# A change to a kernel

A Trainium2 kernel in Tile. Each change is traced through the code before it is run; then its result is given, and at the end why.

## The inputs

From the reference program:

~~~python
D_MODEL = 1024
BATCH = 1
SEQ = 256
DEPTH = 2
CHUNK = 64
D_A = 512
CONV_A_WIDTH = 31
D_B = 512
POOL_WINDOWS = (2, 4, 8, 16)
POOL_GROUPS = len(POOL_WINDOWS)
POOL_GROUP_DIM = D_B // POOL_GROUPS
D_MIX_EVEN = D_A + D_B
IN_EVEN = 2 * D_A + D_B
D_C = 512
CONV_C_WIDTH = 3
D_D = 512
SGU_BLOCK = 128
SGU_HEADS = 4
SGU_HEAD_DIM = D_D // SGU_HEADS
D_MIX_ODD = D_C + D_D
IN_ODD = 3 * D_C + 2 * D_D
D_FF_DENSE = 2816
N_EXPERTS = 8
TOP_K = 2
D_FF_EXPERT = 3584
ALPHA = (2 * DEPTH) ** 0.25
BETA = (8 * DEPTH) ** -0.25
LN_EPS = 1e-5
N_EVEN = (DEPTH + 1) // 2
N_ODD = DEPTH // 2
kernel_name = "hybrid_conv_pool_shortconv_sgu_moe_deepnorm"
~~~

The reference program's inputs, by name, type and shape:

~~~text
x: float32 [1, 256, 1024]
even_w_in: float32 [1, 1024, 1536]
even_conv_a_w: float32 [1, 31, 512]
even_conv_a_b: float32 [1, 512]
even_norm_a_g: float32 [1, 512]
even_norm_a_b: float32 [1, 512]
even_pool_w: float32 [1, 4, 128, 128]
even_pool_scale: float32 [1, 512]
even_w_out: float32 [1, 1024, 1024]
even_ln1_g: float32 [1, 1024]
even_ln1_b: float32 [1, 1024]
even_ffn_w_gate: float32 [1, 1024, 2816]
even_ffn_w_up: float32 [1, 1024, 2816]
even_ffn_w_down: float32 [1, 2816, 1024]
even_ln2_g: float32 [1, 1024]
even_ln2_b: float32 [1, 1024]
odd_w_in: float32 [1, 1024, 2560]
odd_conv_c_w: float32 [1, 3, 512]
odd_sgu_norm_g: float32 [1, 512]
odd_sgu_norm_b: float32 [1, 512]
odd_sgu_w: float32 [1, 4, 128, 128]
odd_sgu_b: float32 [1, 4, 128]
odd_w_out: float32 [1, 1024, 1024]
odd_ln1_g: float32 [1, 1024]
odd_ln1_b: float32 [1, 1024]
odd_router: float32 [1, 1024, 8]
odd_moe_w_gate: float32 [1, 8, 1024, 3584]
odd_moe_w_up: float32 [1, 8, 1024, 3584]
odd_moe_w_down: float32 [1, 8, 3584, 1024]
odd_ln2_g: float32 [1, 1024]
odd_ln2_b: float32 [1, 1024]
~~~

## The kernel

This version passes the check below. Parts that the changes do not touch are left out, as marked.

~~~python
from collections import deque
from contextlib import ExitStack
import concourse.bass as bass
import concourse.tile as tile
from concourse import mybir
from concourse._compat import with_exitstack
F32 = mybir.dt.float32
F32R = mybir.dt.float32r
I32 = mybir.dt.int32
U32 = mybir.dt.uint32
AF = mybir.ActivationFunctionType
OP = mybir.AluOpType
AX = mybir.AxisListType
PSUM = bass.MemoryType.PSUM
P = 128
T = 256
D = 1024
DB = D // P
FF = 2816
FE = 3584
# ... lines 21 to 34 left out
LAST_CUT = 2
AHEAD = {"ft": (0, 50), "fd": (15, 24), "fa": (2, 18), "fc": (3, 48), "fe": (7, 52), "fb": (8, 80), "f0": (9, 18), "f1": (10, 60)}
TAIL, TAIL_HI, TAIL_LO = 12, 2, 1
RANK_AT = 3
FILL = (5, 2, 5, 4)
PUMPS = (9, 9, 10, 6, 10)
PLAIN_B, PLAIN_Y = 0, 1
HOLD_AT, HOLD_FF = 2, 9
CUT_FF, CUT_GATE = 3, 6
FIRST_CUT = 1
WARM = (6, 0, 0)
# ... lines 46 to 52 stand in the diff
        self.tiles = tiles
    def __getitem__(self, at):
        p, k, f = at
        if isinstance(k, int):
            return self.tiles[k // 4][p, k % 4, f]
        q = k.start // 4
        return self.tiles[q][p, k.start - 4 * q:k.stop - 4 * q, f]
@with_exitstack
def tile_trunk(ctx: ExitStack, tc: tile.TileContext, a: dict, out: bass.AP, caps=CAPS, starts=STARTS,
               stop=None, dump=None):
    nc = tc.nc
    te, ve, se, pe_, sy = nc.tensor, nc.vector, nc.scalar, nc.gpsimd, nc.sync
    ctx.enter_context(tc.manual_schedule())
    consts = ctx.enter_context(tc.tile_pool(name="consts", bufs=1))
# ... lines 67 to 72 left out
    fx = ctx.enter_context(tc.tile_pool(name="fx", bufs=1, side="right"))
# ... lines 74 to 76 left out
    def bank(tag="mm"):
        return psum.tile([P, 512], F32, name=tag, tag=tag)
    def mm(o, lhsT, rhs, start, stop):
        te.matmul(o, lhsT, rhs, start=start, stop=stop)
# ... lines 81 to 83 left out
    def cols_chunk(w, c0):
        chunks.append((lambda: w[:, c0:c0 + 256].rearrange("(k p) f -> p k f", p=P), DB, 256))
# ... lines 86 to 89 left out
    def raw_half(n):
        c, h = divmod(n, 2)
        src, k, f = chunks[c]
        if c not in raws:
            tag = ahead.get(c, "raw")
            raws[c] = slot_pools[tag[:2]].tile([P, k, f], F32, name="raw", tag=tag)
# ... lines 96 to 104 left out
        return raws[c][:, :, h * P:(h + 1) * P] if k == DB else raws[c][:, h * k // 2:(h + 1) * k // 2, :]
    spare = []
    made = {"hi": 0, "lo": 0}
    plain = set()
    def prep(hi_to, lo_to):
        hi_to, lo_to = (min(v, 2 * len(chunks) - 1) for v in (hi_to, lo_to))
        while made["hi"] <= hi_to:
# ... lines 112 to 114 left out
            if n not in his and n not in plain:
                his[n] = hip.tile(list(r.shape), F32R, name="whi")
                se.activation(his[n], r, AF.Copy)
        while made["lo"] <= lo_to:
            n = made["lo"]
            made["lo"] += 1
            if n not in los and n not in plain:
                r = raw_half(n)
                los[n] = lop.tile(list(r.shape), F32R, name="wlo")
                ve.tensor_tensor(los[n], r, his[n].bitcast(F32), op=OP.subtract)
    def spare_half():
        if not spare:
            two = rawp.tile([P, 2, D], F32R, name="held", tag="raw")
            spare.extend((two[:, 0, :], two[:, 1, :]))
        return spare.pop(0)
    def hold(n):
        r = raw_half(n)
        for d in (his, los):
            if n not in d:
                d[n] = spare_half().rearrange("p (k f) -> p k f", k=r.shape[1])
                if d is his:
                    se.activation(his[n], r, AF.Copy)
                else:
                    ve.tensor_tensor(los[n], r, his[n].bitcast(F32), op=OP.subtract)
    def use(count=1):
# ... lines 140 to 181 left out
    NFB = FE // 512
    held_by = {"raw": [-1] * 8}
    held_by.update({tag: [-2] for tag in AHEAD})
    for c in range(max(c1 for _, c1 in AHEAD.values())):
        tag = min((v[0], t) for t, v in held_by.items() if t == "raw" or AHEAD[t][0] <= c < AHEAD[t][1])[1]
        held_by[tag] = held_by[tag][1:] + [c]
        if tag != "raw":
            ahead[n_moe // 2 + c] = tag
    passes = [[(p, n - n0) for p, n0 in starts if 0 <= n - n0 < NFB] for n in range(max(n0 for _, n0 in starts) + NFB)]
    plan = []
    for n, g in enumerate(passes):
        gate = [("g", p, f) for p, f in g]
        up = [("u", p, f) for p, f in g]
        dn = [("d", p, f) for p, f in passes[n - 1]] if n else []
        plan += gate + (dn + up if len(g) > 1 else up + dn)
    plan += [("d", p, f) for p, f in passes[-1]]
# ... lines 198 to 207 stand in the diff
    if len(passes[-1]) == 1 and caps[last] < P:
        plan.insert(len(plan) - 2, plan.pop(len(plan) - 5))
    def expert(p, w, r0, nr, c0, ncol):
        def src():
            if p and p not in eid_reg:
                eid_reg[p] = sy.value_load(ctli[0:1, p:p + 1], min_val=0, max_val=NE - 1)
            if p == 0:
                v = w[0, r0:r0 + nr, c0:c0 + ncol]
            else:
                v = w[bass.ds(eid_reg[p], 1), r0:r0 + nr, c0:c0 + ncol].rearrange("o r f -> (o r) f")
            return v.rearrange("(k p) f -> p k f", p=P)
# ... lines 219 to 225 stand in the diff
            else:
                expert(p, mg if what == "g" else mu, h * 512, 512, f * 512, 512)
    def stay_warm(n, w, m=None):
        m = w[:, 0:512] if m is None else m
        b = bank("acc") if n else None
        for _ in range(n):
            mm(b[:, :m.shape[1]], w[:, 0:P], m, True, True)
    ev = ctx.enter_context(ExitStack())
    evp = ev.enter_context(tc.tile_pool(name="evp", bufs=1))
    lrow = evp.tile([48, P], F32, name="lrow")
# ... lines 236 to 238 left out
    warm = consts.tile([P, 1], F32)
    pe_.memset(warm, 0.0)
    se.activation(warm, warm, AF.Sigmoid)
# ... lines 242 to 245 left out
    ones = consts.tile([P, P], F32)
    ve.memset(ones, 1.0)
    ident = consts.tile([P, P], F32)
    ve.memset(ident, 1.0)
    pe_.affine_select(ident, ident, pattern=[[1, P]], compare_op=OP.is_equal, fill=0.0, base=0,
                      channel_multiplier=-1)
    stay_warm(WARM[0], ones, ones)
    upper = consts.tile([P, P], F32)
    pe_.affine_select(upper, ones, pattern=[[1, P]], compare_op=OP.is_gt, fill=0.0, base=0,
                      channel_multiplier=-1)
    def bcast(src, n):
        return bass.AP(tensor=src.tensor, offset=src.offset, ap=[[0, P], [1, n]])
    def row_bcast(pool, src, n, name, tag=None):
        t = pool.tile([P, n], F32, name=name, tag=tag or name)
        pe_.dma_start(t, bcast(src, n))
# ... lines 261 to 267 left out
    def load_vecs():
        b = bank()
        te.transpose(b[:, 0:28], vrow, ident[:28, :28])
        te.transpose(b[:, 128:252], crow, ident[:124, :124])
        se.activation(vecs, b[:, 0:28], AF.Copy)
        se.activation(convw, b[:, 128:252], AF.Copy)
    def load_gains():
        b = bank("acc")
        te.transpose(b[:, 0:48], lrow, ident[:48, :48])
        se.activation(lnv, b[:, 0:48], AF.Copy)
    def split_T(src, dst, t):
        for q in range(2):
            b = bank()
            for k in range(4):
                te.transpose(b[:, k * P:(k + 1) * P], src[:, (4 * q + k) * P:(4 * q + k + 1) * P], ident)
# ... lines 283 to 285 left out
    def gained_T(dst, t, q, ln):
        bs = [bank("acc" if t else "mm") for _ in range(2)]
        for k in range(4):
            c = 4 * q + k
            o = bs[k // 2][:, k % 2 * P:(k % 2 + 1) * P]
            if t in quick:
                mm(o, X[:, t, c * P:(c + 1) * P], quick[t][0], True, True)
            else:
                te.transpose(o, X[:, t, c * P:(c + 1) * P], ident)
        for k in range(4):
            c = 4 * q + k
            o = bs[k // 2][:, k % 2 * P:(k % 2 + 1) * P]
            g, b = (lnv[:, 16 * LNS.index(ln) + i + c:][:, :1] for i in (0, 8))
            if k < 2:
                se.activation(dst[:, k, :], o, AF.Identity, scale=g, bias=b)
            else:
                ve.tensor_scalar(dst[:, k, :], o, g, b, op0=OP.mult, op1=OP.add)
    def turn_split(dst, ln):
        cs = {}
        def turn(t, q, part):
            h = dst[:, 4 * q:4 * q + 4, t * P:(t + 1) * P]
            if part == 0:
                cs[t, q] = evac[0][:, 512 * q:512 * (q + 1)].rearrange("p (k f) -> p k f", k=4)
                gained_T(cs[t, q], t, q, ln)
                se.activation(h, cs[t, q], AF.Copy)
# ... lines 311 to 314 left out
    def ws_tile(w, xT, b=None, t=None):
        wh, wl = w
        if b is None:
            b = bank()
        o, ol = b, b[:, :T]
        if t is not None:
            o = ol = b.rearrange("p (s u f) -> p s u f", s=2, u=2)[:, :, t, :]
        for k in range(DB):
            x_, xl = xT[:, k, :], xT[:, k, :T]
            if t is not None:
                x_ = xl = x_.rearrange("p (s u f) -> p s u f", s=2, u=2)[:, :, t, :]
            if k < DB - 1:
                mm(o, wh[:, k, :], x_, k == 0, False)
                mm(ol, wl[:, k, :], xl, False, False)
            else:
                mm(ol, wl[:, k, :], xl, False, False)
                mm(o, wh[:, k, :], x_, False, True)
        return b
    evac = []
    def combine(b, o=None):
        c = evac[0][:, 1024 + T * (evac[1] % 2):][:, 0:T]
        se.activation(c, b[:, T:], AF.Copy)
        if o is None:
            o = evac[0][:, T * (evac[1] % 4):][:, 0:T]
        evac[1] += 1
        ve.tensor_tensor(o, b[:, :T], c, op=OP.add)
        return o
    def wm(o, lh, ll, wh, wl, start, stop):
        mm(o, lh, wh, start, False)
        mm(o, ll, wh, False, False)
        mm(o, lh, wl, False, stop)
    def split(dst_hi, dst_lo, y, scale=None):
        if scale is None:
            se.activation(dst_hi, y, AF.Copy)
            ve.tensor_tensor(dst_lo, y, dst_hi.bitcast(F32), op=OP.subtract)
        else:
            se.activation(dst_hi, y, AF.Copy, scale=scale)
            ve.scalar_tensor_tensor(dst_lo, y, scale, dst_hi.bitcast(F32), op0=OP.mult, op1=OP.subtract)
    def rstd_of(v):
        n = v.shape[1]
# ... lines 355 to 365 left out
        ve.tensor_scalar(e, v, EPS, None, op0=OP.add)
        ve.tensor_scalar(y.bitcast(I32), e.bitcast(I32), -0.5, float(RSQRT_SEED), op0=OP.mult, op1=OP.add)
        h = [new("ln_h") for _ in range(2)]
# ... lines 369 to 371 left out
        ve.scalar_tensor_tensor(t, u, 5.0 / 3.0, u, op0=OP.add, op1=OP.mult)
        ve.scalar_tensor_tensor(z, t, 1.25, y, op0=OP.add, op1=OP.mult)
        ve.scalar_tensor_tensor(r, times(z, h[1]), 2.25, z, op0=OP.add, op1=OP.mult)
# ... lines 375 to 379 left out
    def half(h):
        return slice(h * 512, (h + 1) * 512)
    def stats(parts):
        st = small.tile([P, len(parts), 6], F32, name="ln_st")
        for i, s in enumerate(parts):
            ve.bn_stats(st[:, i, :], s)
        return aggregate(st)
    def residual(xres, acc, t, h, st):
        s = slice(h * 512, (h + 1) * 512)
        ve.scalar_tensor_tensor(xres[:, t, s], xres[:, t, s], ALPHA, acc, op0=OP.mult, op1=OP.add)
        ve.bn_stats(st[:, h, :], xres[:, t, s])
    quick = {}
    def unit(t, st, fast):
# ... lines 393 to 396 left out
        if fast:
            ve.tensor_scalar(off, mv[:, 0:1], -1.0, None, op0=OP.mult)
            for h in range(2):
                s = slice(h * 512, (h + 1) * 512)
                se.activation(r[:, s], r[:, s], AF.Identity, bias=off)
            rs = rstd_of(mv[:, 1:2])
            diag = lnp.tile([P, P], F32, name="rstds", bufs=2)
            ve.tensor_scalar(diag, ident, rs, None, op0=OP.mult)
# ... lines 405 to 408 left out
        for h in range(2):
            s = slice(h * 512, (h + 1) * 512)
            se.activation(r[:, s], r[:, s], AF.Identity, scale=rs, bias=off)
    def affine(t, g, b):
        for h in range(2):
            s = slice(h * 512, (h + 1) * 512)
            r = X[:, t, s]
            if t in quick:
                se.activation(r, r, AF.Copy, scale=quick[t][1])
            pe_.tensor_tensor(r, r, g[:, s], op=OP.mult)
            pe_.tensor_tensor(r, r, b[:, s], op=OP.add)
    def gains(which):
        rows = fx.tile([P, 2, D], F32, name="rows", tag="fd")
        for i, w in enumerate(("_g", "_b")):
            pe_.dma_start(rows[:, i, :], bcast(a[which + w][0], D))
        return rows[:, 0, :], rows[:, 1, :]
    def residual_ln(acc, lhs, ws, which, turn, nxt, more, last=False):
        g, b = gains(which)
        sts = [small.tile([P, 2, 6], F32, name="ln_st") for _ in range(2)]
        left = [[(h, i) for h in range(2) for i in range(len(ws))] for _ in range(2)]
        if which == "even_ln1":
            left[0].sort(key=lambda o: (o[1] > 1, o[1] if o[1] < 2 else 0))
        def rows(t, upto):
            while left[t] and len(left[t]) > 2 * len(ws) - upto:
                h, i = left[t].pop(0)
                s = half(h)
                lh, ll = lhs(i, t)
                wm(acc[t][h], lh, ll, ws[i][0][:, 0, s], ws[i][1][:, 0, s], False, i == len(ws) - 1)
        rows(0, 8)
        rows(1, 8 if last else TURN_AT[0])
        for h in range(2):
            residual(X, acc[0][h], 0, h, sts[0])
        unit(0, sts[0], not last)
        residual(X, acc[1][0], 1, 0, sts[1])
        if last:
            residual(X, acc[1][1], 1, 1, sts[1])
        turn(0, 0, 0)
        rows(1, TURN_AT[1])
        turn(0, 1, 0)
        rows(1, 8)
        turn(0, 0, 1)
        if not last:
            residual(X, acc[1][1], 1, 1, sts[1])
        turn(0, 1, 1)
        at = state["use"]
        prep(state["use"] + (more if last or not FAST1 else HI1), made["lo"] - 1)
        unit(1, sts[1], FAST1 and not last)
        prep(state["use"] + more, state["use"] + (0 if last else more - 1 if not FAST1 else LO1))
        if last or AFF:
            affine(0, g, b)
        if last:
            stay_warm(WAIT[0], ws[-1][0][:, 0, :])
        nxt(0, 0)
        if last:
# ... lines 463 to 466 left out
        if not last:
            prep(at + more, at + more - 1)
        nxt(0, 1)
        if not (last or AFF):
# ... lines 471 to 474 left out
        if last:
            stay_warm(WAIT[2], ws[-1][0][:, 0, :])
    def out_proj(yT, hook=None, plain_y=None):
        acc = [[bank("acc") for _ in range(2)] for _ in range(2)]
        ks = (4, 5, 6, 7, 0, 1, 2, 3)
        def lhs(i, t):
            return yT[:, ks[i], t * P:(t + 1) * P], yT[:, ks[i], T + t * P:T + (t + 1) * P]
        for i in range(4):
            w = use() if plain_y is None else use_plain()
# ... lines 484 to 504 left out
    pe_.iota(ramp, pattern=[[0, 4], [1, 16]], base=1, channel_multiplier=0, allow_small_or_imprecise_dtypes=True)
# ... lines 506 to 520 left out
    for m, n in ((m0, T), (m1, P)):
        for g in range(4):
            pe_.affine_select(m[:, g, :], m[:, g, :], pattern=[[1, n]], compare_op=OP.is_ge, fill=0.0, base=0,
                              channel_multiplier=-1)
            pe_.affine_select(m[:, g, :], m[:, g, :], pattern=[[-1, n]], compare_op=OP.is_ge, fill=0.0,
                              base=(2 << g) - 1, channel_multiplier=1)
# ... lines 527 to 546 left out
        for _ in range(min(n, len(bg))):
# ... lines 548 to 571 left out
    for pair in range(2):
        for h in range(2):
            s = ws3(use())
            sig[h] = evp.tile([P, T], F32, name=f"sig{h}")
            se.activation(sig[h], s, AF.Sigmoid)
            if pair == 0 and h == 0:
# ... lines 578 to 580 left out
        for h in range(2):
            ve.tensor_tensor(hc[:, 2 * pair + h, CP:], ws3(use()), sig[h], op=OP.mult)
            pump(PUMPS[0])
        if pair == 0:
            conv_of((0, 1))
    se.activation(warm, sig[0][:, 0:1], AF.Silu)
    bt = evp.tile([P, 2, 512], F32, name="bt")
    bs = [bank("acc") for _ in range(2)]
    for q in range(4):
        w = use_plain() if PLAIN_B else use()
        for t in range(2):
            for j in range(2):
                k = 2 * q + j
                if PLAIN_B:
                    mm(bs[t], x32[:, k, t * P:(t + 1) * P], w[:, j, :], k == 0, k == DB - 1)
                    continue
                wh, wl = w
                wm(bs[t], xT[:, k, t * P:(t + 1) * P], xT[:, k, T + t * P:T + (t + 1) * P], wh[:, j, :],
                   wl[:, j, :], k == 0, k == DB - 1)
# ... lines 600 to 602 left out
    for t in range(2):
        se.activation(bt[:, t, :], bs[t], AF.Copy)
    yT = Halves([fx.tile([P, 4, 2 * T], F32R, name=f"yT{q}", tag=f"f{q}") for q in range(2 - PLAIN_Y)])
    pooled = evp.tile([P, 4, T], F32, name="pooled")
    bs = [bank("acc") for _ in range(2)]
    for g in range(4):
        o = bs[g // 2][:, (g % 2) * T:(g % 2 + 1) * T]
        mm(o, bt[:, 0, g * P:(g + 1) * P], m0[:, g, :], True, False)
        mm(o[:, P:], bt[:, 1, g * P:(g + 1) * P], m1[:, g, :], False, True)
    pump(PUMPS[2])
    for q in range(2):
        se.activation(pooled[:, 2 * q:2 * q + 2, :], bs[q].rearrange("p (j t) -> p j t", j=2), AF.Copy)
    bs = [bank("acc") for _ in range(2)]
    for g in range(4):
        mm(bs[g // 2][:, (g % 2) * T:(g % 2 + 1) * T], gw[:, g, :], pooled[:, g, :], True, True)
    pump(PUMPS[4])
    yb = evp.tile([P, 4, T], F32, name="yb")
    for g in range(4):
        o = bs[g // 2][:, (g % 2) * T:(g % 2 + 1) * T]
        if PLAIN_Y:
            se.activation(yb[:, g, :], o, AF.Copy, scale=vec("even_pool_scale", g))
# ... lines 624 to 627 left out
    def conv_norm(i):
# ... lines 629 to 632 left out
        bs = []
        for t in range(2):
            bs.append(bank())
            for j in range(4):
                te.transpose(bs[t][:, j * P:(j + 1) * P], z[:, j, t * P:(t + 1) * P], ident)
        mv = small.tile([P, 2, 2], F32, name="ln_mv2", bufs=1)
        for t, b in enumerate(bs):
# ... lines 640 to 643 left out
        for q in range(2):
            c = slice(q * 256, (q + 1) * 256)
            for t in range(2):
                ve.tensor_scalar(zn[:, t, c], bs[t][:, c], mv[:, t, 0:1], rs[:, t:t + 1], op0=OP.subtract,
                                 op1=OP.mult)
    def conv_out(q):
        b = bank()
        for jj in range(2):
            for t in range(2):
                te.transpose(b[:, jj * T + t * P:jj * T + (t + 1) * P],
                             zn[:, t, (2 * q + jj) * P:(2 * q + jj + 1) * P], ident)
        for jj in range(2):
            j = 2 * q + jj
            s = evp.tile([P, T], F32, name="prod", bufs=3)
            se.activation(s, b[:, jj * T:(jj + 1) * T], AF.Silu, scale=vec("even_norm_a_g", j),
# ... lines 659 to 682 left out
    def ff_down(i):
        for j in range(2):
            wh, wl = use()
            y = hT[i, j]
            for t in range(2):
                for h in range(2):
                    s = slice(h * 512, (h + 1) * 512)
                    wm(acc[t][h], y[:, t * P:(t + 1) * P], y[:, T + t * P:T + (t + 1) * P], wh[:, 0, s],
                       wl[:, 0, s], i == 0 and j == 0, False)
    def ff_hidden(i, j, bg_, bu):
        sg = combine(bg_)
        se.activation(sg, sg, AF.Silu)
        s = combine(bu)
        ve.tensor_tensor(s, s, sg, op=OP.mult)
# ... lines 697 to 700 left out
    def ff_first(t, part):
        if t == part == 0:
            first.extend(use(4))
            firsts.extend(bank() for _ in range(4))
        for i in range(CUT_FF) if part == 0 else range(CUT_FF, 4):
            ws_tile(first[i], x1T, firsts[i], t)
    acc, lhs, ws = out_proj(yT, hook, yb if PLAIN_Y else None)
# ... lines 708 to 712 left out
    x1T = big.tile([P, DB, 2 * T], F32R, name="big")
    residual_ln(acc, lhs, ws, "even_ln1", turn_split(x1T, "even_ln1"), ff_first, 4 + 3)
# ... lines 715 to 718 left out
    acc = [[bank("acc") for _ in range(2)] for _ in range(2)]
    for i in range(1, NFP):
# ... lines 721 to 724 left out
        b = [ws_tile(use(), x1T) for _ in range(2)]
        b += [ws_tile(use(), x1T) for _ in range(2)]
# ... lines 727 to 735 left out
    fy = ctx.enter_context(tc.tile_pool(name="fy", bufs=1, side="right"))
    slot_pools.update(ra=rawp, f0=fx, f1=fx, fd=fx, ft=fx, fe=fe, fa=fy, fb=fy, fc=fy)
    fa = fy.tile([P, 2, 1024], F32, name="fa")
    fb = fy.tile([P, 2 * 1024 + 4], F32, name="fb")
    fc = fy.tile([P, 4, 512], F32, name="fc")
    for i, v in enumerate((a["odd_sgu_norm_g"][0], a["odd_sgu_norm_b"][0],
                           a["odd_sgu_b"][0].rearrange("h i -> (h i)"))):
        pe_.dma_start(fc[:, i, :], bcast(v, 512))
    sgg, sgb, sbs = (fc[:, i, :] for i in range(3))
    sw = fc[:, 3, :].rearrange("p (h j) -> p h j", h=4)
    pe_.dma_start(sw, a["odd_sgu_w"][0].rearrange("h i j -> i h j"))
    swT = fb[:, 1024:1536].rearrange("p (h i) -> p h i", h=4)
    pe_.affine_select(sw, sw, pattern=[[0, 4], [-1, P]], compare_op=OP.is_ge, fill=0.0, base=0,
                      channel_multiplier=1)
    vd = fa[:, 0, :].rearrange("p (t c) -> p t c", t=2)
    first, firsts = [], []
    def gate_rows(t, part):
        if t == part == 0:
            first.extend(use(4))
            firsts.extend(bank() for _ in range(2))
        b = firsts[t]
        for k in range(CUT_GATE) if part == 0 else range(CUT_GATE, DB):
            wh, wl = first[k // 2]
            wm(b, x2T[:, k, t * P:(t + 1) * P], x2T[:, k, T + t * P:T + (t + 1) * P], wh[:, k % 2, :],
               wl[:, k % 2, :], k == 0, k == DB - 1)
        if part == 0:
            return
        se.activation(vd[:, t, :], b, AF.Gelu_apprx_tanh)
# ... lines 764 to 766 left out
        ve.scalar_tensor_tensor(vd[:, t, :], vd[:, t, :], rs, sgb, op0=OP.mult, op1=OP.add)
    x2T = Halves([fx.tile([P, 4, 2 * T], F32R, name=f"x2T{q}", tag=f"f{q}") for q in range(2)])
    residual_ln(acc, ff_lhs, ws, "even_ln2", turn_split(x2T, "even_ln2"), gate_rows, 4 + 3)
# ... lines 770 to 772 left out
    b = bank()
    for h in range(4):
        te.transpose(b[:, h * P:(h + 1) * P], sw[:, h, :], ident)
    se.activation(fb[:, 1024:1536], b, AF.Copy)
    yT = big.tile([P, DB, 2 * T], F32R, name="big")
    uT = fa[:, 1, :].rearrange("p (j t) -> p j t", j=4)
    for pair in range(2):
        for h in range(2):
            w = use()
            j = 2 * pair + h
            s = combine(ws_tile(w, x2T))
            se.activation(uT[:, j, :], s, AF.Gelu_apprx_tanh)
    vT = fb[:, 0:1024].rearrange("p (j t) -> p j t", j=4)
    for pair in range(2):
        for h in range(2):
            w = use()
            combine(ws_tile(w, x2T), vT[:, 2 * pair + h, :])
    for n in range(2):
        b = bank()
        for h in range(4):
            mm(b[:, h * P:(h + 1) * P], vd[:, n, h * P:(h + 1) * P], swT[:, h, :], True, True)
        s = fc[:, 3, :]
        ve.tensor_tensor(s, b, sbs, op=OP.add)
# ... lines 796 to 801 left out
    for pair in range(2):
        for h in range(2):
            w = use()
            j = 2 * pair + h
# ... lines 806 to 809 left out
            for k in (1, 2):
                ve.scalar_tensor_tensor(vT[:, j, :], gc[:, k:k + T], vecs[:, 16 + 4 * k + j:17 + 4 * k + j],
                                        vT[:, j, :], op0=OP.mult, op1=OP.add)
    for pair in range(2):
        for h in range(2):
            w = use()
            j = 2 * pair + h
# ... lines 817 to 819 left out
    rt = lnp.tile([P, DB, NE], F32, name="rt")
    pe_.dma_start(rt, a["odd_router"][0].rearrange("(k p) e -> p k e", p=P))
    tri = [[0, 2], [1, NE]]
    iota_e2 = consts.tile([P, 2, NE], F32)
    pe_.iota(iota_e2, pattern=tri, base=0, channel_multiplier=0, allow_small_or_imprecise_dtypes=True)
    vals = consts.tile([P, 6, NE], F32)
    pe_.iota(vals[:, 4, :], pattern=[[1, NE]], base=0, channel_multiplier=0, allow_small_or_imprecise_dtypes=True)
    iota_p = consts.tile([P, NE, NE], F32)
    pe_.iota(iota_p, pattern=[[1, NE], [0, NE]], base=0, channel_multiplier=0,
             allow_small_or_imprecise_dtypes=True)
    keyofs = consts.tile([P, NE], F32)
    pe_.iota(keyofs, pattern=[[-1, NE]], base=NE - 1, channel_multiplier=0,
             allow_small_or_imprecise_dtypes=True)
    ve.memset(keyofs[:, 0:1], 65536.0)
    capt = consts.tile([P, NE], F32)
# ... lines 835 to 849 stand in the diff
    xrT = []
    def logits_T(t, q, part):
        if part == 0:
            if not xrT:
                two = big.tile([P, 2, DB, P], F32, name="xrt", tag="big")
                xrT.extend(two[:, i] for i in range(2))
            gained_T(xrT[t][:, 4 * q:4 * q + 4, :], t, q, "odd_ln1")
    def logits(t, part):
        if part:
            return
        b = bank()
        for k in range(DB):
            mm(b[:, :NE], xrT[t][:, k, :], rt[:, k, :], k == 0, k == DB - 1)
        ve.max(m8[:, t, :], b[:, :NE])
        ve.max_index(idx[:, t, :], m8[:, t, :], b[:, :NE])
    se.activation(warm, warm, AF.Exp)
    acc, lhs, ws = out_proj(yT)
    residual_ln(acc, lhs, ws, "odd_ln1", logits_T, logits, 4, True)
# ... lines 868 to 874 left out
    ve.tensor_tensor(sel, e1, e2, op=OP.add)
    sm = cst([P, 4, 2], "sm")
    ve.tensor_tensor(sm[:, 0, :], m8[:, :, 1], m8[:, :, 0], op=OP.subtract)
    se.activation(sm[:, 1, :], sm[:, 0, :], AF.Exp)
    se.activation(warm, sm[:, 1, 0:1], AF.Silu)
    b = bank()
    mm(b[:, 0:8], upper, sel[:, 0, :], True, True)
    mm(b[:, 8:16], upper, sel[:, 1, :], True, False)
    mm(b[:, 8:16], ones, sel[:, 0, :], False, True)
    bc = bank()
    mm(bc[:, 0:8], ones, sel[:, 0, :], True, False)
    mm(bc[:, 0:8], ones, sel[:, 1, :], False, True)
    stay_warm(WAIT[3], ws[-1][0][:, 0, :])
    s1, cnt = vals[:, 0:2, :], vals[:, 5, :]
    ve.scalar_tensor_tensor(s1, b[:, 0:16].rearrange("p (t e) -> p t e", t=2), 1.0, sel, op0=OP.add,
                            op1=OP.mult)
    gates = vals[:, 2:4, :]
    def gating():
        ve.tensor_scalar(sm[:, 2, :], sm[:, 1, :], 1.0, None, op0=OP.add)
# ... lines 894 to 897 left out
        ve.tensor_tensor(gates, e1, e2, op=OP.add)
# ... lines 899 to 902 left out
    def later(d, f, *args):
        events.setdefault(clock["n"] + d, []).append((f, args))
# ... lines 905 to 911 left out
    def step():
        tick()
        n = state["use"]
        return use(), raw_half(n)
# ... lines 916 to 920 left out
    def ranking():
        key, rank = cst([P, NE], "key"), cst([P, NE], "rank")
        ve.scalar_tensor_tensor(key, cnt, 8.0, keyofs, op0=OP.mult, op1=OP.add)
        c = mop.tile([P, 6, NE, NE], F32, name="bypos", tag="mh", bufs=2)
        ve.tensor_tensor(c[:, 0], key[:, None, :].to_broadcast(sq), key[:, :, None].to_broadcast(sq), op=OP.is_gt)
        ve.tensor_reduce(rank, c[:, 0], axis=AX.X, op=OP.add)
# ... lines 927 to 929 left out
        ve.tensor_reduce(valsP, c, axis=AX.X, op=OP.add)
# ... lines 931 to 933 left out
    blocks = [_blocks(c) for c in caps]
    Xg, Sg = {}, {}
    many = {}
    def nth(what):
        many[what] = many.get(what, -1) + 1
        return many[what]
    def part_of(pool, tag, n, shape, dt):
        i = nth(tag)
        if i == 0:
            many[tag, 0] = pool.tile([P, n] + shape, dt, name=tag + "s", tag=tag)
        return many[tag, 0][:, i % n]
# ... lines 945 to 948 left out
    def slot64(i):
        if i % 4 == 0:
            return own()[:, 0:512].rearrange("p (k s) -> p k s", s=64)
        if "f1" not in many:
            many["f1"] = fx.tile([P, 3, DB, 64], F32, name="f1k", tag="f1")
        return many["f1"][:, i % 4 - 1]
    def own():
        if "fe" not in many:
            many["fe"] = fe.tile([P, 2048], F32, name="fek", tag="fe")
        return many["fe"]
    def picked(wide):
        i = nth(wide)
        if not wide:
            return slot64(i - 1) if i else mop.tile([P, DB, 64], F32, name="xg0", tag="xgw", bufs=1)
        return mop.tile([P, DB, 2 * P], F32R, name="xgw", bufs=1) if i % 2 else \
            fx.tile([P, DB, 2 * P], F32R, name="xgw2", tag="f0")
    def taker(p, wide):
        i = nth(("sgT", wide))
        if p in (0, last):
            return mop.tile([P, T], F32R if wide else F32, name="sgT", bufs=1)
        if not wide:
# ... lines 970 to 978 stand in the diff
            ve.tensor_scalar(S[:, t, :], it, sv[:, t, p:p + 1], None, op0=OP.is_equal)
        G = S
        if p == last:
            G = mop.tile([P, 2, P], F32, name="S", bufs=2)
            for t in range(2):
                ve.tensor_scalar(G[:, t, :], it, sv[:, t, p:p + 1], gate(p, t), op0=OP.is_equal, op1=OP.mult)
        xg = picked(wide)
        Xg[p, bi] = xg
        def pick(q):
            b = bank()
            for k in range(4):
                for t in range(2):
                    mm(b[:, k * n:(k + 1) * n], X[:, t, (4 * q + k) * P:(4 * q + k + 1) * P], S[:, t, 0:n],
                       t == 0, t == 1)
            ks = slice(4 * q, 4 * q + 4)
            b = b[:, 0:4 * n].rearrange("p (k f) -> p k f", k=4)
# ... lines 995 to 1001 stand in the diff
                te.transpose(b[:, t * P:(t + 1) * P], G[:, t, :], ident)
            o = Sg[p, bi] = taker(p, wide)
            later(1, se.activation, o.bitcast(F32) if p == last else o, b[:, :T], AF.Copy)
        later(1, pick, 0)
        later(2, pick, 1)
        if (p, bi) != (0, 0):
            later(4, flip)
        return flip
    sgate, mh = {}, {}
    def late():
        if "fd" not in many:
            many["fd"] = fx.tile([P, 2048], F32, name="fdk", tag="fd")
        return many["fd"]
# ... lines 1015 to 1053 stand in the diff
            elif n == 512:
                s = row0()
# ... lines 1056 to 1061 stand in the diff
        s = sgate.pop((p, f, bi))
        ve.tensor_tensor(s, v, s, op=OP.mult)
# ... lines 1064 to 1101 stand in the diff
            if spill[bi]:
                later(1, spilled, p, f, bi, macc[p, bi])
        if f == NFB - 1:
            for bi in range(len(spill)):
                if spill[bi]:
                    ends.append((p, bi))
                else:
                    finish(p, bi)
            if p == max((n0, i, q) for i, (q, n0) in enumerate(starts) if n0 == dict(starts)[p])[2]:
                while ends:
                    finish(*ends.popleft())
    ends = deque()
    def finish(p, bi):
# ... lines 1115 to 1124 stand in the diff
            for t in range(2):
# ... lines 1126 to 1132 stand in the diff
            else:
                ve.tensor_tensor(y, y, b, op=OP.add)
    parts = {}
    def settle(p, bi, h):
        y = (ysum if spills[p][bi] else macc)[p, bi][h]
        hi, lo = (keep(fy, "fa")[:, i, :] for i in range(2))
        split(hi, lo, y)
        parts[p, bi, h] = hi, lo
    def settled(p, bi):
# ... lines 1142 to 1149 stand in the diff
        b = bank()
# ... lines 1151 to 1160 stand in the diff
        ve.scalar_tensor_tensor(r, b, gate(p, t), r, op0=OP.mult, op1=OP.add)
    gathers = {}
    at = len(passes)
    for n, g in reversed(list(enumerate(passes))):
        for p in [p for p, f in reversed(g) if n and f == 0]:
            at = min(at, n)
            for bi in reversed(range(len(blocks[p]))):
                at -= 1
                gathers[("u",) + passes[at][-1]] = (p, bi)
    total_at = plan.index(("d", starts[0][0], NFB - 1)) - 3
    flip = gather(0, 0)
    gating()
    prep(state["use"] + FILL[0], state["use"] + FILL[1])
    drain()
    later(4, flip)
    prep(state["use"] + FILL[2], state["use"] + FILL[3])
    total = []
    def start_total():
        total.append(fx.tile([P, 2, D], F32, name="total", tag="ft"))
        for i in range(4):
            t, s = i // 2, slice(i % 2 * 512, (i % 2 + 1) * 512)
            later(1 + 3 * i, pe_.tensor_scalar, total[0][:, t, s], X[:, t, s], ALPHA, None, OP.mult)
    def over_capacity():
        R = total[0]
        flag = nc.values_load(ctli[0:1, NE:NE + 1], min_val=0, max_val=1)
        with tc.If(flag > 0):
# ... lines 1187 to 1189 left out
            ve.tensor_reduce(capE, c.rearrange("p a e -> p e a"), axis=AX.X, op=OP.add)
# ... lines 1191 to 1193 left out
            xf = fx.tile([P, DB, T], F32, name="xf", tag="f0")
            for t in range(2):
                for q in range(2):
                    b = bank()
                    for k in range(4):
                        te.transpose(b[:, k * P:(k + 1) * P], X[:, t, (4 * q + k) * P:(4 * q + k + 1) * P], ident)
                    se.activation(xf[:, 4 * q:4 * q + 4, t * P:(t + 1) * P], b.rearrange("p (k f) -> p k f", k=4),
                                  AF.Copy)
            for e in range(NE):
                with tc.For_i(0, FE, P) as f0:
                    wgu = fy.tile([P, 2, DB, P], F32, name="fbgu", tag="fc")
                    for i, w in enumerate((mg, mu)):
# ... lines 1206 to 1208 left out
                    bs = [bank(), bank()]
                    for i in range(2):
                        for k in range(DB):
                            mm(bs[i][:, :T], wgu[:, i, k, :], xf[:, k, :], k == 0, k == DB - 1)
                    s = mop.tile([P, T], F32, name="fbh", tag="mh", bufs=2)
                    se.activation(s, bs[0][:, :T], AF.Silu)
                    ve.tensor_tensor(s, s, bs[1][:, :T], op=OP.mult)
                    for t in range(2):
                        for h in range(2):
                            sl = slice(h * 512, (h + 1) * 512)
                            b = bank()
                            mm(b, s[:, t * P:(t + 1) * P], wdt[:, sl], True, True)
                            ve.scalar_tensor_tensor(R[:, t, sl], b, over[:, t, e:e + 1], R[:, t, sl], op0=OP.mult,
                                                    op1=OP.add)
    F = {}
    def carry(t, h):
        F[t, h] = bank("acc" if t else "mm")
        mm(F[t, h], ident, total[0][:, t, half(h)], True, False)
    end = len(plan) - len(passes[-1])
    for n, item in enumerate(plan):
# ... lines 1229 to 1232 left out
        if item in gathers:
            later(1, gather, *gathers[item])
# ... lines 1235 to 1239 left out
        if n == end - CARRY_AT:
            for (t, h), d in CARRY.items():
                if d < 4:
                    later(d, carry, t, h)
        if n >= end:
            drain()
        if n == len(plan) - 1:
            for (t, h), d in CARRY.items():
                if d >= 4:
                    later(d - 3, carry, t, h)
# ... lines 1250 to 1255 left out
    for i, n in enumerate(("odd_ln2_g", "odd_ln2_b")):
        pe_.dma_start(lnf[:, i, :], bcast(a[n][0], D))
    for bi in range(len(blocks[last])):
        if spills[last][bi]:
            spilled(last, NFB - 1, bi, macc[last, bi])
        else:
            n = len(macc[last, bi])
            ysum[last, bi] = [row0() for _ in range(n)]
            if n == 1:
                y, b = ysum[last, bi][0], macc[last, bi][0]
                se.activation(y[0:64], b[0:64], AF.Copy)
                ve.tensor_copy(y[64:P], b[64:P])
            else:
                se.activation(ysum[last, bi][0], macc[last, bi][0], AF.Copy)
                ve.tensor_copy(ysum[last, bi][1], macc[last, bi][1])
    for t in range(2):
        for h in range(2):
            nb = len(blocks[last])
# ... lines 1274 to 1280 stand in the diff
    mv = small.tile([P, 2, 2], F32, name="ln_mv2", bufs=1)
    less = small.tile([P, 2], F32, name="ln_less", bufs=1)
    y = total[0]
    for t in range(2):
        st = small.tile([P, 2, 6], F32, name="ln_st")
        for h in range(2):
            if (t, h) not in CARRY:
                ve.tensor_tensor(y[:, t, half(h)], F[t, h], y[:, t, half(h)], op=OP.add)
                F[t, h] = y[:, t, half(h)]
            ve.bn_stats(st[:, h, :], F[t, h])
        ve.bn_aggr(mv[:, t, :], st)
        ve.tensor_scalar(less[:, t:t + 1], mv[:, t, 0:1], -1.0, None, op0=OP.mult)
        for h in range(2):
            se.activation(y[:, t, half(h)], F[t, h], AF.Identity, bias=less[:, t:t + 1])
            pe_.tensor_tensor(y[:, t, half(h)], y[:, t, half(h)], lnf[:, 0, half(h)], op=OP.mult)
    rs = rstd_of(mv[:, :, 1])
    for t in range(2):
        for h in range(2):
            r = y[:, t, half(h)]
# ... lines 1300 to 1306 stand in the diff
        "odd_sgu_norm_b", "odd_sgu_w", "odd_sgu_b", "odd_w_out", "odd_ln1_g", "odd_ln1_b", "odd_router",
        "odd_moe_w_gate", "odd_moe_w_up", "odd_moe_w_down", "odd_ln2_g", "odd_ln2_b"]
def kernel(**inputs):
    import numpy as _np
    import concourse.bacc as _bacc
    from concourse.bass_utils import run_bass_kernel_spmd as _run
    nc = _bacc.Bacc("TRN2", target_bir_lowering=False, num_devices=1)
    arrays, args = {}, {}
    for name in _INS:
        v = _np.ascontiguousarray(inputs[name])
        arrays[f"in_{name}"] = v
        args[name] = nc.dram_tensor(f"in_{name}", v.shape, mybir.dt.from_np(v.dtype), kind="ExternalInput").ap()
# ... lines 1319 to 1323 left out
~~~

## The check

Each version is built for the chip and then run in the instruction-level simulator with its race detector on. The run must end, and the outputs must be finite and agree with the reference within bounds. A version can fail by a data race, a semaphore race, a deadlock, NaN or inf, wrong values, a read of memory that it has not written, or a refusal by the build. The simulator fills memory that was never written with NaN and refuses most reads of bytes that still belong to an earlier tile. Tile gives a tile its slot at its first write; tiles of one tag take their slots in the order in which the code first writes them, while other ready work may be reordered; a deadlock over slots is found when the kernel is built.

## Change 1, to the kernel above

~~~diff
--- before.py
+++ after.py
@@ -46,7 +46,7 @@
 FAST1, AFF, HI1, LO1 = True, False, 5, 4
 ZL = (1, 3)
 TURN_AT = (6, 6)
-CAPS = (64, 192, 128, 128, 64, 64, 64, 64)
+CAPS = (64, 160, 128, 128, 64, 64, 64, 64)
 STARTS = ((0, 0), (2, 4), (1, 11), (4, 11), (5, 11), (6, 11), (3, 18), (7, 21))
 class Halves:
     def __init__(self, tiles):
@@ -198,10 +198,10 @@
     last = starts[-1][0]
     spills, kept = {}, []
     for p, n0 in starts:
-        kept = [(n, k) for n, k in kept if n + NFB > n0]
+        kept = [(m, k) for m, k in kept if m + NFB > n0]
         spills[p] = []
-        for _, wide in _blocks(caps[p]):
-            k = 2 if wide else 1
+        for _, n in _blocks(caps[p]):
+            k = 2 if n == P else 1
             spills[p].append(sum(v for _, v in kept) + k > 4)
             if not spills[p][-1]:
                 kept.append((n0, k))
@@ -219,7 +219,7 @@
         chunks.append((src, nr // P, ncol))
     for what, p, f in plan:
         for h in range(2):
-            if not any(wide for _, wide in _blocks(caps[p])):
+            if not any(n == P for _, n in _blocks(caps[p])):
                 plain.update((2 * len(chunks), 2 * len(chunks) + 1))
             if what == "d":
                 expert(p, md, f * 512 + h * 256, 256, 0, D)
@@ -835,15 +835,11 @@
     for p in range(NE):
         ve.memset(capt[:, p:p + 1], float(caps[p]))
     slots = {}
-    for base, wide in {(b0, w0) for c in caps for b0, w0 in _blocks(c)}:
-        t_ = consts.tile([P, P], F32, name=f"slot{base}_{int(wide)}")
-        if wide:
-            pe_.iota(t_, pattern=[[1, P]], base=base + 1, channel_multiplier=0,
-                     allow_small_or_imprecise_dtypes=True)
-        else:
-            pe_.iota(t_.rearrange("p (a s) -> p a s", a=2), pattern=[[0, 2], [1, 64]], base=base + 1,
-                     channel_multiplier=0, allow_small_or_imprecise_dtypes=True)
-        slots[base, wide] = t_
+    for base, n in {(b0, n0) for c in caps for b0, n0 in _blocks(c)}:
+        t_ = consts.tile([P, P], F32, name=f"slot{base}_{n}")
+        pe_.iota(t_.rearrange("p (a s) -> p a s", s=n), pattern=[[0, P // n], [1, n]], base=base + 1,
+                 channel_multiplier=0, allow_small_or_imprecise_dtypes=True)
+        slots[base, n] = t_
     def cst(shape, name, dt=F32):
         return consts.tile(shape, dt, name=name)
     m8, idx, idf = cst([P, 2, NE], "m8"), cst([P, 2, NE], "idx", U32), cst([P, 2, NE], "idf")
@@ -970,9 +966,8 @@
             return own()[:, 512 + T * (i % 6):][:, 0:T]
         return keep(fy, "fa")[:, 2:4, :].rearrange("p a (k s) -> p (a k) s", s=T)[:, i % 4, :]
     def gather(p, bi):
-        base, wide = blocks[p][bi]
-        it = slots[base, wide]
-        n = P if wide else 64
+        base, n = blocks[p][bi]
+        it, wide = slots[base, n], n == P
         S = mop.tile([P, 2, P], F32, name="S", bufs=2)
         sv = s1P if p else s1
         for t in range(2):
@@ -995,7 +990,7 @@
             if wide:
                 later(1, split, xg[:, ks, 0:n], xg[:, ks, n:2 * n], b)
             else:
-                later(1, se.activation, xg[:, ks, :], b, AF.Copy)
+                later(1, se.activation, xg[:, ks, 0:n], b, AF.Copy)
         def flip():
             b = bank()
             for t in range(2):
@@ -1015,39 +1010,48 @@
     def row0():
         i = nth("row0") % 2
         return late()[:, 512 * i:512 * (i + 1)]
-    def over_halves(p, wide_mm, narrow_mm):
-        kinds = [w for _, w in blocks[p]]
+    def over_halves(p, mms):
+        kinds = [n for _, n in blocks[p]]
         for pair in range(2):
-            if len(set(kinds)) == 1:
+            got = [(h,) + step() for h in (2 * pair, 2 * pair + 1)] if len(kinds) > 1 else None
+            if got is None:
                 for h in (2 * pair, 2 * pair + 1):
-                    (w, raw), = [step()]
-                    for bi, wide in enumerate(kinds):
-                        wide_mm(h, bi, *w) if wide else narrow_mm(h, bi, raw)
+                    mms[kinds[0]](h, 0, *step())
                 continue
-            got = [(h,) + step() for h in (2 * pair, 2 * pair + 1)]
-            for now in (False, True) if pair == 0 else (True, False):
+            for bi in (1, 0) if pair == 0 else (0, 1):
                 for h, w, raw in got:
-                    for bi, wide in enumerate(kinds):
-                        if wide == now:
-                            wide_mm(h, bi, *w) if wide else narrow_mm(h, bi, raw)
+                    mms[kinds[bi]](h, bi, w, raw)
     def project(what, p, f):
         bs = [bank() for _ in blocks[p]]
-        def wide_mm(h, bi, wh, wl):
+        def wide_mm(h, bi, w, raw):
             for j in range(2):
                 k = 2 * h + j
                 l = Xg[p, bi][:, k, :]
-                wm(bs[bi], l[:, 0:P], l[:, P:2 * P], wh[:, j, :], wl[:, j, :], k == 0, k == DB - 1)
-        def narrow_mm(h, bi, raw):
+                wm(bs[bi], l[:, 0:P], l[:, P:2 * P], w[0][:, j, :], w[1][:, j, :], k == 0, k == DB - 1)
+        def narrow_mm(h, bi, w, raw):
             for j in range(2):
                 k = 2 * h + j
                 for c in range(2):
                     mm(bs[bi][64 * c:64 * c + 64, 0:256], Xg[p, bi][:, k, :], raw[:, j, 256 * c:256 * c + 256],
                        k == 0, k == DB - 1)
-        over_halves(p, wide_mm, narrow_mm)
-        for bi, (base, wide) in enumerate(blocks[p]):
-            later(1, shaped, p, f, what, bi, bs[bi] if wide else bs[bi][:, 0:256])
+        def slim_mm(h, bi, w, raw):
+            for j in range(2):
+                for c in range(2):
+                    at = 64 * j + 32 * c
+                    mm(bs[bi][at:at + 32, 0:256], Xg[p, bi][:, 2 * h + j, 0:32], raw[:, j, 256 * c:256 * c + 256],
+                       h == 0, h == 3)
+        over_halves(p, {P: wide_mm, 64: narrow_mm, 32: slim_mm})
+        for bi, (base, n) in enumerate(blocks[p]):
+            later(1, shaped, p, f, what, bi, bs[bi] if n == P else bs[bi][:, 0:256])
     def shaped(p, f, what, bi, v):
         n = v.shape[1]
+        slim = blocks[p][bi][1] == 32
+        if slim:
+            i = 512 + 5 * T * (nth("sums32") % 2)
+            t = own()[0:64, i:i + T]
+            se.activation(t, v[64:P], AF.Copy)
+            ve.tensor_tensor(t, v[0:64], t, op=OP.add)
+            v = t
         if what == "g":
             if p == 0:
                 s = mop.tile([P, n], F32, name="sgate", bufs=1)
@@ -1056,6 +1060,8 @@
             else:
                 i = 4 + nth("sgate") % 4
                 s = late()[:, n * i:n * (i + 1)]
+            if slim:
+                s = s[0:64]
             sgate[p, f, bi] = s
             se.activation(s, v, AF.Silu)
             return
@@ -1064,38 +1070,41 @@
         later(1, turned, p, f, bi, s)
     def turned(p, f, bi, s):
         b = bank()
-        n = s.shape[1]
+        m, n = s.shape
         for k in range(n // P):
-            te.transpose(b[:, k * P:(k + 1) * P], s[:, k * P:(k + 1) * P], ident)
-        later(1, parted if n == 512 else copied, p, f, bi, b[:, 0:n])
+            te.transpose(b[:, k * m:(k + 1) * m], s[:, k * P:(k + 1) * P], ident[:m, :m])
+        later(1, parted if n == 512 else copied, p, f, bi, b[:, 0:n // P * m])
     def parted(p, f, bi, v):
         y = mop.tile([P, 4, 2 * P], F32R, name="mh", bufs=2)
         split(y[:, :, 0:P], y[:, :, P:2 * P], v.rearrange("p (k s) -> p k s", k=4))
         mh.setdefault((p, f), {})[bi] = y
     def copied(p, f, bi, v):
         y = part_of(fy, "fb", 8, [256], F32) if p else mop.tile([P, 256], F32, name="mh0", tag="mh", bufs=2)
+        y = y[:, 0:v.shape[1]]
         ve.tensor_copy(y, v)
         mh.setdefault((p, f), {})[bi] = y
     macc, ysum = {}, {}
     def down(p, f):
         rows = mh.pop((p, f))
         spill = spills[p]
-        for bi, (_, wide) in enumerate(blocks[p]):
+        for bi, (_, n) in enumerate(blocks[p]):
             if f == 0 or spill[bi]:
-                macc[p, bi] = [bank("mm" if spill[bi] else "acc") for _ in range(2 if wide else 1)]
+                macc[p, bi] = [bank("mm" if spill[bi] else "acc")[:, 0:256 if n == 32 else 512]
+                               for _ in range(2 if n == P else 1)]
         def ends_of(bi, j):
             return (f == 0 or spill[bi]) and j == 0, (f == NFB - 1 or spill[bi]) and j == 3
-        def wide_mm(j, bi, wh, wl):
+        def wide_mm(j, bi, w, raw):
             l = rows[bi][:, j, :]
             for h in range(2):
                 s = slice(h * 512, (h + 1) * 512)
-                wm(macc[p, bi][h], l[:, 0:P], l[:, P:2 * P], wh[:, 0, s], wl[:, 0, s], *ends_of(bi, j))
-        def narrow_mm(j, bi, raw):
-            at = j % 2 * P + j // 2 * 64
-            for c in range(2):
-                mm(macc[p, bi][0][64 * c:64 * c + 64, :], rows[bi][:, at:at + 64], raw[:, 0, 512 * c:512 * c + 512],
+                wm(macc[p, bi][h], l[:, 0:P], l[:, P:2 * P], w[0][:, 0, s], w[1][:, 0, s], *ends_of(bi, j))
+        def narrow_mm(j, bi, w, raw):
+            n = blocks[p][bi][1]
+            at = (j % 2 * 2 + j // 2) * n
+            for c in range(P // n):
+                mm(macc[p, bi][0][n * c:n * c + n, :], rows[bi][:, at:at + n], raw[:, 0, 8 * n * c:8 * n * (c + 1)],
                    *ends_of(bi, j))
-        over_halves(p, wide_mm, narrow_mm)
+        over_halves(p, {P: wide_mm, 64: narrow_mm, 32: narrow_mm})
         if f == NFB - 1 and p == last:
             return
         for bi in range(len(blocks[p])):
@@ -1115,10 +1124,10 @@
         at = max(clock["n"] + 2, clock["free"])
         clock["free"] = at + 8
         d = at - clock["n"]
-        if not blocks[p][bi][1]:
+        if blocks[p][bi][1] < P:
             later(d, settled, p, bi)
             for t in range(2):
-                later(d + 3 + 2 * t, scatter64, p, bi, t)
+                later(d + 3 + 2 * t, scatter_few, p, bi, t)
             return
         for h in range(2):
             later(d + 4 * h, settle, p, bi, h)
@@ -1126,7 +1135,7 @@
                 later(d + 4 * h + 3 + t, scatter, p, bi, t, h)
     def spilled(p, f, bi, banks):
         if f == 0:
-            ysum[p, bi] = [part_of(fy, "fc", 4, [512], F32) for _ in banks]
+            ysum[p, bi] = [part_of(fy, "fc", 4, [512], F32)[:, 0:b.shape[1]] for b in banks]
         for y, b in zip(ysum[p, bi], banks):
             if f == 0:
                 ve.tensor_copy(y, b)
@@ -1142,8 +1151,9 @@
         if spills[p][bi]:
             parts[p, bi] = ysum[p, bi][0]
             return
-        y = parts[p, bi] = part_of(fy, "fc", 4, [512], F32)
-        se.activation(y, macc[p, bi][0], AF.Copy)
+        b = macc[p, bi][0]
+        y = parts[p, bi] = part_of(fy, "fc", 4, [512], F32)[:, 0:b.shape[1]]
+        se.activation(y, b, AF.Copy)
     def gate(p, t):
         return gates[:, t, 0:1] if p == 0 else gateP[:, t, p:p + 1]
     def scatter(p, bi, t, h):
@@ -1151,10 +1161,14 @@
         for i, y in enumerate(parts[p, bi, h]):
             mm(b, Sg[p, bi][:, t * P:(t + 1) * P], y, i == 0, i == 1)
         later(1, taken, p, t, h, b)
-    def scatter64(p, bi, t):
-        for h in range(2):
-            b, r = bank(), slice(64 * h, 64 * h + 64)
-            mm(b, Sg[p, bi][r, t * P:(t + 1) * P], parts[p, bi][r, :], True, True)
+    def scatter_few(p, bi, t):
+        n = blocks[p][bi][1]
+        for h in range(2):
+            b = bank()
+            for i in range(64 // n):
+                c = 64 // n * h + i
+                r = slice(n * c, n * c + n)
+                mm(b[:, 8 * n * i:8 * n * (i + 1)], Sg[p, bi][r, t * P:(t + 1) * P], parts[p, bi][r, :], True, True)
             later(1, taken, p, t, h, b)
     def taken(p, t, h, b):
         r = total[0][:, t, half(h)]
@@ -1274,7 +1288,7 @@
             for bi in range(nb):
                 if (t, h) not in F:
                     F[t, h] = bank()
-                y, r = (ysum[last, bi][h], slice(0, P)) if blocks[last][bi][1] else \
+                y, r = (ysum[last, bi][h], slice(0, P)) if blocks[last][bi][1] == P else \
                     (ysum[last, bi][0], slice(64 * h, 64 * h + 64))
                 mm(F[t, h], Sg[last, bi][r, t * P:(t + 1) * P].bitcast(F32), y[r],
                    bi == 0 and (t, h) not in CARRY, bi == nb - 1)
@@ -1300,7 +1314,7 @@
             ve.scalar_tensor_tensor(r, r, rs[:, t:t + 1], lnf[:, 1, half(h)], op0=OP.mult, op1=OP.add)
             sy.dma_start(out[0][t * P:(t + 1) * P, half(h)], r)
 def _blocks(c):
-    return [(i, True) for i in range(0, c - 127, 128)] + ([(c - 64, False)] if c % 128 else [])
+    return [(i, P) for i in range(0, c - P + 1, P)] + ([(c - c % P, c % P)] if c % P else [])
 _INS = ["x", "even_w_in", "even_conv_a_w", "even_conv_a_b", "even_norm_a_g", "even_norm_a_b", "even_pool_w",
         "even_pool_scale", "even_w_out", "even_ln1_g", "even_ln1_b", "even_ffn_w_gate", "even_ffn_w_up",
         "even_ffn_w_down", "even_ln2_g", "even_ln2_b", "odd_w_in", "odd_conv_c_w", "odd_sgu_norm_g",
~~~

### Trace

1. The hunks in order.
- `CAPS[1]` goes from 192 to 160, which changes `capt` and the blocks of position 1.
- Spill planning: loop names change, and `k = 2 if n == P else 1`.
- `plain` test: `n == P` replaces `wide`.
- `slots`: one iota form `[[0, P // n], [1, n]]`, with `consts` tiles `slot{base}_{n}`.
- `gather`: `n` comes from the block, and the copy goes to `xg[:, ks, 0:n]`.
- `over_halves` dispatches by width. New `slim_mm` writes PSUM partitions `at:at + 32`. `shaped` adds the two partition halves into `own()[0:64, i:i + T]`.
- `sgate` is cut to `s[0:64]` for the slim block.
- `turned` and `copied` take m partitions and `ident[:m, :m]`. `down` cuts banks to 256 columns, and `narrow_mm` is generalised to n = 32.
- `finish` calls `scatter_few`.
- `spilled` and `settled` cut `fc` parts to the bank width.
- `scatter_few` replaces `scatter64`, with `64 // n` matmuls per bank.
- The last combine tests `== P`.
- `_blocks` returns widths.

2. Blocks. `_blocks(160)`: `range(0, 33, 128)` gives (0, 128), and the tail is (128, 32). 128 gives [(0, 128)] and 64 gives [(0, 64)]. Only p = 1 has two blocks, kinds [128, 32]. The old order, narrow first on pair 0 and wide first on pair 1, equals `(1, 0)` then `(0, 1)`. For one block, `*step()` supplies (w, raw), which matches the new signatures. `last` = 7 has width 64 and keeps its old path.

3. Spills. p=0 keeps (0,1) and p=2 keeps (4,2). At n0 = 11, with NFB = 7, the test 4 + 7 > 11 is false, so `kept` is emptied. p=1 keeps 2 + 1, p=4 keeps 1 (total 4), and p=5 and p=6 spill. This is the same as with 192, so the slim block accumulates in an `acc` bank across f.

4. Slots and gather. For n = 32 the iota holds 129..160 four times over 128 columns. `pick` writes `b[:, k*32:(k+1)*32]` with t = 0 starting and t = 1 stopping. The groups run one after another, and a start clears bits only, so finished columns keep their data. `xg[:, ks, 0:32]` is written, and `slim_mm` reads only `0:32`. After `flip`, row s of `Sg` is slot 129 + s % 32.

5. `slim_mm`: do four open groups in one bank wipe each other? (j, c) gives at = 0, 32, 64, 96, one quadrant each. The Trainium skill, "PSUM — Partial Sum Buffer", states that the zero region is the bank times the quadrants written, and that groups in different quadrants are independent. h runs 0, 1, 2, 3 for bi = 1, with the start at h = 0. Partitions 0:64 sum the even k and 64:128 sum the odd k, all with K = 128 in one row tile. The sums are whole.

6. `shaped`, slim. ScalarE copies `v[64:P]` into `t` on partitions 0:64, then `ve.tensor_tensor(t, v[0:64], t)` has one PSUM input and one SBUF input, both starting at partition 0. Both engines touch one bank, but the add reads `t` and so follows the copy. Whether the builder accepts the ScalarE shift from partition 64 to 0 the Trainium skill does not say. The multiply `s, v, s` has both SBUF inputs at partition 0.

7. Does `t` overlap live data in `own()`? i = 512 or 512 + 1280 = 1792, ending at 2048, inside the tile. `taker` hands narrow blocks `own()[:, 512 + T * (i % 6):]`, i = `nth(("sgT", False))`, counted also for p = 0 and 7, which return other tiles. The gather order needs running. Passes number 28. Going backwards:
- p=7 gathers at pass 20.
- p=3 gathers at pass 17.
- Pass 11 is listed 1, 4, 5, 6 and is reversed: 6 at 10, 5 at 9, 4 at 8, (1,1) at 7, (1,0) at 6.
- p=2 gathers at pass 3.

Narrow flips therefore number p0 = 0, (1,1) = 1, 4 = 2, 5 = 3, 6 = 4, 7 = 5. Offsets used are 768, 1024, 1280 and 1536, up to 1792. Slots 0 (512) and 5 (1792) are free, and `slot64` uses 0:512. `sums32` alternates gate at 512 and up at 1792, each read before its next write in program order. No overlap arises.

8. `turned` and `down`. s is [64, 256]: row 32c + slot, column x holds hidden 256c + x. Transpose k writes `b[:, 64k:64k+64]`, so column 64k + 32c + slot holds hidden 256c + 128k + partition. Row block j = 2c + k needs the offset (2k + c)·32, and `(j % 2 * 2 + j // 2) * n` gives 0, 64, 32, 96 for j = 0..3, which matches. For n = 64 it gives 0, 128, 64, 192, as the old formula did. Output c = 0..3 goes to quadrant c with columns `256c:256(c+1)` of `raw`, 256 wide as the bank was cut. Each quadrant gets its own start at f = 0, j = 0.

9. `settled` copies [128, 256] into an `fc` part, and `scatter_few` reads only those columns.

10. `scatter_few`, n = 32. For h = 0, one `b = bank()` is taken:
- i = 0: r = 0:32, output `b[:, 0:256]`.
- i = 1: r = 32:64, output `b[:, 256:512]`.

For h = 1, r = 64:96 and 96:128, again sharing one bank. The columns 256c map correctly to `half(h)`. Both operands start at partition 32c with K = 32. The Trainium skill, "TensorE: Matmul & The Clock Gate", states that such slices land in distinct row groups and run concurrently, starting about 4 ns apart. Both outputs span M = 128, all four quadrants of the same bank. Does anything order them? They are adjacent on TensorE, and neither reads the other's result. Tile gives two TensorE instructions queue order only, which does not suffice across row tiles of one tiling mode that write one bank and quadrant. The Trainium skill, "PSUM — Partial Sum Buffer", states that two row tiles writing one bank and quadrant raise the collision error, and that software must synchronise them. The old `scatter64` took a fresh bank per row tile, and n = 64 still does, since `range(1)` gives one matmul. For n = 32 the pair is unguarded: a PSUM bank conflict when (1,1) finishes at f = 6.

11. Remaining places. A capacity of 160 sends any overflow through `over_capacity`, whose middle lines are left out. SBUF growth is nil, because `slot128_32` replaces the old tail slot tile.

12. Weighing. Indices, accumulation flags and buffer offsets all close. The partition shift in step 6 and the operands at partition 96 are legal or unstated, so no refusal follows from the printed lines. The fault in step 10 stands in the instruction stream on every schedule: two row tiles write one bank with no semaphore between them. The forecast is a data race of the PSUM bank conflict kind in `scatter_few`, with a refusal of the same pair at build time as the next candidate.

Verdict before the run: it fails with a data race (chance of passing: 30 in 100).

### Result

The version failed with a data race.

~~~text
PsumBankConflict: PSUM bank conflict (core 0): PE WRITE(mm_8315) and the earlier PE WRITE(mm_8315) both use PSUM bank 5, partitions 0-31, and nothing orders them: the earlier instruction is PE instruction #4719 and engine PE is only synchronized with PE instructions through #4706. PSUM collision: two Tensor Engine matmuls from different row tiles (stationary operands at SBUF partitions 0 and 32, tiling mode 32x128) write the same PSUM bank quadrant (partitions 0-127 and 0-127) without ordering. The PE array runs different row tiles of one tiling mode concurrently; on trn2 this is NRT error 1004 (PSUM_COLLISION) at 4 or more fp32 columns per matmul and silently wrong sums at 1-2 columns.
Prior Instruction I-8316 :  PE Matmult wait:S[Activation_49]>=609 out=[dt.float32@mm_8315_set:[[512, 128], [1, 256]]] in=[dt.float32@fcs_4774_set+1536:[[2048, 32], [1, 256]], dt.float32@fek_4671_set+768:[[2048, 32], [1, 128]]] start_tensor_calc=True stop_tensor_calc=True tile_size=(32, 128) tile_position=(0, 0) 
Current Instruction I-8317 :  PE Matmult out=[dt.float32@mm_8315_set+256:[[512, 128], [1, 256]]] in=[dt.float32@fcs_4774_set+67072:[[2048, 32], [1, 256]], dt.float32@fek_4671_set+66304:[[2048, 32], [1, 128]]] start_tensor_calc=True stop_tensor_calc=True tile_size=(32, 128) tile_position=(32, 0)  update:S[PE_49]+=2
~~~

## Trying a fix

Step 10 found it: I-8316 and I-8317 are the i = 0 and i = 1 matmuls of `scatter_few` with h = 0, at tile positions (0, 0) and (32, 0), both in mm_8315. Here each row tile gets its own bank.

~~~diff
--- before.py
+++ after.py
@@ -1128,5 +1128,7 @@
             later(d, settled, p, bi)
             for t in range(2):
-                later(d + 3 + 2 * t, scatter_few, p, bi, t)
+                k = 64 // blocks[p][bi][1]
+                for i in range(k):
+                    later(d + 3 + 2 * (k * t + i), scatter_few, p, bi, t, i)
             return
         for h in range(2):
@@ -1162,15 +1164,14 @@
             mm(b, Sg[p, bi][:, t * P:(t + 1) * P], y, i == 0, i == 1)
         later(1, taken, p, t, h, b)
-    def scatter_few(p, bi, t):
+    def scatter_few(p, bi, t, i):
         n = blocks[p][bi][1]
         for h in range(2):
-            b = bank()
-            for i in range(64 // n):
-                c = 64 // n * h + i
-                r = slice(n * c, n * c + n)
-                mm(b[:, 8 * n * i:8 * n * (i + 1)], Sg[p, bi][r, t * P:(t + 1) * P], parts[p, bi][r, :], True, True)
-            later(1, taken, p, t, h, b)
-    def taken(p, t, h, b):
-        r = total[0][:, t, half(h)]
+            b = bank()[:, 0:8 * n]
+            c = 64 // n * h + i
+            r = slice(n * c, n * c + n)
+            mm(b, Sg[p, bi][r, t * P:(t + 1) * P], parts[p, bi][r, :], True, True)
+            later(1, taken, p, t, h, b, slice(8 * n * i, 8 * n * (i + 1)))
+    def taken(p, t, h, b, c=slice(0, 512)):
+        r = total[0][:, t, half(h)][:, c]
         ve.scalar_tensor_tensor(r, b, gate(p, t), r, op0=OP.mult, op1=OP.add)
     gathers = {}
~~~

Each bank now holds one row tile's output, and reuse waits for its `taken`. Width 64 keeps its timing. Width 32 makes four calls at d + 3, 5, 7 and 9, two banks each, so no call opens more banks than before. The last passes the 8 steps reserved in `clock["free"]`, but the next scatter starts 11 steps after `at`. Bank pressure in left-out lines and a hidden later fault remain the risks. Chance of passing: 82 in 100.

The patched version passed the check.

The run confirms that, with `b = bank()[:, 0:8 * n]` filled by one matmul, the race detector, the slot allocation and the values all pass; it was not run on a chip. The patch cures the fault. It gives up the shared bank: eight `taken` adds of 256 columns replace four of 512, over four steps instead of two. Taking a bank per `i` inside `scatter_few` is another place, with four banks in one call; no run tested it.

## Why change 1 failed

The rule stands in the message and in the Trainium skill, "PSUM — Partial Sum Buffer": different row tiles may not write one bank and quadrant at the same time, and software must keep them apart; disjoint columns do not help. Before the change, `b, r = bank(), slice(64 * h, 64 * h + 64)` gave each row tile its own bank. A chip would be harmed: error 1004 is stated for 4 or more fp32 columns, and these matmuls write 256 (not run on a chip).

The trace in hindsight. Step 10 decided it. One line of step 1 is wrong, without effect on the forecast: only `turned` takes m partitions and `ident[:m, :m]`, while `copied` keeps all 128 partitions and cuts its columns by `y = y[:, 0:v.shape[1]]`. The `Sg` offset 768 of step 7 shows in `fek_4671_set+768`, although the lines that run the events of `later` are left out; step 11 left `over_capacity` open. The build accepted the ScalarE partition shift of step 6, the operands at partition 96 and the conflicting pair, which removes step 12's refusal candidate. The patched version keeps `slim_mm`, `shaped` and `down` unchanged, so steps 5 to 9 hold in the simulator; on the chip they are not run. The trace named no second fault, and the run of the patched version showed none.

To carry over. When a change puts several matmuls with K below 128 into one PSUM bank, list the start partition of each one's operands: different row tiles of one tiling mode writing the same bank and quadrant need a wait or an explicit drain between them or separate PSUM tiles in different banks, even when their columns are disjoint.
